# A change to a kernel

A Trainium2 kernel in raw Bass. Each change is traced through the code before it is run; then its result is given, and at the end why.

## The inputs

From the reference program:

~~~python
D_MODEL = 1024
BATCH = 1
SEQ = 256
DEPTH = 2
ATT_GROUPS = ((128, 1), (512, 4), (2048, 16))
HEADS_PER_GROUP = 4
N_ATT_HEADS = HEADS_PER_GROUP * len(ATT_GROUPS)
ATT_HEAD_DIM = 64
ATT_WIDTH = N_ATT_HEADS * ATT_HEAD_DIM
ATT_OUT_WIDTH = HEADS_PER_GROUP * ATT_HEAD_DIM
BLOCK = 128
ALIBI_MAX = 8.0
NEG_INF = -1e30
RET_HEADS = 8
RET_KEY_DIM = 64
RET_VAL_DIM = 128
RET_QK_WIDTH = RET_HEADS * RET_KEY_DIM
RET_V_WIDTH = RET_HEADS * RET_VAL_DIM
RET_CHUNK = 128
ROPE_BASE = 10000.0
D_FF = 2816
N_EXPERTS = 8
TOP_K = 2
EPS = 1e-6
IN_SIZES = (ATT_WIDTH, ATT_WIDTH, ATT_WIDTH, RET_QK_WIDTH, RET_QK_WIDTH, RET_V_WIDTH, RET_V_WIDTH, D_MODEL, D_MODEL)
IN_COLS = sum(IN_SIZES)
IN_SPLIT_POINTS = tuple(int(v) for v in np.cumsum(IN_SIZES)[:-1])
kernel_name = 'hybrid_dilated_retention_moe_block'
_drawn_inputs = setup_inputs
def setup_inputs(seed: int = 0) -> dict:
    key = jax.random.key(seed)
    ks = jax.random.split(key, 24)
    n_dense = (DEPTH + 1) // 2
    n_moe = DEPTH // 2
    f32 = jnp.float32
    def w(k, shape, fan_in):
        return jax.random.normal(k, shape, f32) * (fan_in ** -0.5)
    def gain(k, shape):
        return 1.0 + 0.05 * jax.random.normal(k, shape, f32)
    def bias(k, shape, scale):
        return scale * jax.random.normal(k, shape, f32)
    D = D_MODEL
    return {
        'x': jax.random.normal(ks[0], (BATCH, SEQ, D), f32),
        'c': jax.random.normal(ks[1], (BATCH, D), f32),
        'w_ada': w(ks[2], (DEPTH, D, 6 * D), D),
        'b_ada': bias(ks[3], (DEPTH, 6 * D), 0.02),
        'norm_pre_mix': gain(ks[4], (DEPTH, D)),
        'w_in': w(ks[5], (DEPTH, D, IN_COLS), D),
        'w_att_proj': w(ks[6], (DEPTH, ATT_OUT_WIDTH, D), ATT_OUT_WIDTH),
        'w_ret_proj': w(ks[7], (DEPTH, RET_V_WIDTH, D), RET_V_WIDTH),
        'w_mix_out': w(ks[8], (DEPTH, D, D), D),
        'norm_post_mix': gain(ks[9], (DEPTH, D)),
        'norm_pre_ffn': gain(ks[10], (DEPTH, D)),
        'w_ffn_gate': w(ks[11], (n_dense, D, D_FF), D),
        'w_ffn_up': w(ks[12], (n_dense, D, D_FF), D),
        'w_ffn_down': w(ks[13], (n_dense, D_FF, D), D_FF),
        'w_router': w(ks[14], (n_moe, D, N_EXPERTS), D),
        'b_router': bias(ks[15], (n_moe, N_EXPERTS), 0.01),
        'w_exp_gate': w(ks[16], (n_moe, N_EXPERTS, D, D_FF), D),
        'w_exp_up': w(ks[17], (n_moe, N_EXPERTS, D, D_FF), D),
        'w_exp_down': w(ks[18], (n_moe, N_EXPERTS, D_FF, D), D_FF),
        'norm_post_ffn': gain(ks[19], (DEPTH, D)),
    }
def setup_inputs(seed=0):
    import zlib
    import numpy as np
    out = dict(_drawn_inputs(seed))
    spreads = {}
    factors = {'b_router': 8.0}
    for name, (base, spread) in spreads.items():
        noise = np.random.default_rng([zlib.crc32(name.encode()), seed]).standard_normal(out[name].shape)
        drawn = base * np.exp(spread * noise) if base else spread * noise
        out[name] = __import__('jax').numpy.asarray(drawn.astype(out[name].dtype))
    for name, factor in factors.items():
        out[name] = (out[name] * factor).astype(out[name].dtype)
    return out
~~~

## The kernel

This version passes the check below. Parts that the changes do not touch are left out, as marked.

~~~python
from contextlib import ExitStack
import numpy as np
import concourse.bass as bass
from concourse import mybir
F32 = mybir.dt.float32
F32R = mybir.dt.float32r
I32 = mybir.dt.int32
U32 = mybir.dt.uint32
ALU = mybir.AluOpType
ACT = mybir.ActivationFunctionType
AX = mybir.AxisListType.X
P = 128
EPS = 1e-6
INVALID = 1e33
D, T, LAYERS = 1024, 256, 2
TILES = T // P
KD = D // P
HG, GROUPS, DH = 4, 3, 64
HEADS = HG * GROUPS
RH, RDK, RDV = 8, 64, 128
FF = 2816
EXPERTS = 8
GF = FF // 256
# ... lines 24 to 26 left out
VA, QR, KR, VR, GR, GA, GB = 0, 768, 1280, 1792, 2816, 3840, 4864
WIN_GROUPS = 15
# ... lines 29 to 31 left out
PASS = 3 * GF
# ... lines 33 to 63 left out
FIRST = {}
# ... lines 65 to 67 left out
NUMBER = {n: m for m, n in enumerate(PRODUCTS)}
M_STATIC = len(PRODUCTS)
WIN_M = [NUMBER[FIRST[("win", l)]] for l in range(LAYERS)]
ATT_M = [NUMBER[FIRST[("att", l)]] for l in range(LAYERS)]
FFN_M = NUMBER[FIRST[("gu", 0)]]
WIN_SLABS = 2 * WIN_GROUPS - 1
ATT_FROM, TURN_FROM, RET_FROM = 10, 20, 24
TR_H, TR_RQ, TR_ATT, TR_RET, TR_MIX, TR_H2 = 0, 4, 8, 9, 13, 17
TR_LAYER = 21
BACK = 4
SLOPES = [2.0 ** (-8.0 * (h + 1) / HEADS) for h in range(HEADS)]
LOG_GAMMA = [float(np.log1p(-(2.0 ** (-5.0 - h)))) for h in range(RH)]
def slab_slots():
    slot, before, use, last, count, at, was = [], [], [], {}, {}, 0, False
    f0, f1 = PRODUCTS[FFN_M], PRODUCTS[FFN_M + PASS - 1]
    for n in range(N_STATIC):
# ... lines 84 to 93 left out
        last[j] = n
    return slot, before, use, last, count
SLOT, BEFORE, USE, LAST_USER, USES = slab_slots()
def host_constants():
# ... lines 98 to 108 left out
    half = RDK // 2
# ... lines 110 to 114 left out
    ident = np.eye(P, dtype=np.float32)
    iota = np.tile(np.arange(P, dtype=np.float32)[None], (P, 1))
    before = (np.arange(P)[:, None] < np.arange(P)[None]).astype(np.float32)
    perm = np.concatenate([ident, np.ones((P, P), np.float32), iota, before], 1)
    return np.ascontiguousarray(mix, np.float32), np.ascontiguousarray(perm, np.float32)
def slab_rows(w, kind, l, a, b):
# ... lines 121 to 124 left out
    elif kind == "win":
        last = a == WIN_GROUPS - 1
        v = chunks(w["w_in"][l], 0 if last else 4 * b, KD if last else 4, slice(a * 512, min((a + 1) * 512, IN_COLS)))
    elif kind in ("att", "ret", "mix"):
# ... lines 129 to 140 left out
        for k, (kind, g, h) in enumerate(FFN_ORDER):
            experts[e * PASS + k] = slab_rows(one, kind, 1, g, h)
    return stream, experts
def hybrid_block_kernel(nc, x, c_cols, b_ada, stream, experts, gain_cols, post_mix, post_ffn, w_router, b_router,
                        mix_table, perm_table, out):
    with ExitStack() as ctx:
        def sb(name, shape, dt=F32, where=ctx):
            return where.enter_context(nc.sbuf_tensor(name, shape, dt))
        def sem(name):
            return ctx.enter_context(nc.semaphore(name))
# ... lines 151 to 153 left out
        X = sb("X", [P, TILES, D])
        G = sb("G", [P, 2, D])
        acc0 = sb("acc0", [P, D])
        xt_hi = sb("xt_hi", [P, KD, T], F32R)
        xt_lo = sb("xt_lo", [P, KD, T], F32R)
        perm = sb("perm", [P, 4, P])
        ident, ones, iota, earlier = (perm[:, i, :] for i in range(4))
        c_sb = sb("c_sb", [P, KD])
        c_act = sb("c_act", [P, KD])
        gains = sb("gains", [P, LAYERS * 2, KD])
        shift = sb("shift", [P, LAYERS * 2, KD])
        scale = sb("scale", [P, LAYERS * 2, KD])
        ssum = sb("ssum", [P, TILES])
# ... lines 167 to 172 stand in the diff
        mixer = ExitStack()
        qkT = sb("qkT", [P, HEADS, T], where=mixer)
        qT, kT = qkT[:, 0:HEADS // 2, :], qkT[:, HEADS // 2:, :]
# ... lines 176 to 190 left out
        r_sum = sb("r_sum", [P, TILES, RH], where=mixer)
        r_var, r_std = (v[:, :, :, :].rearrange("p g h t -> p (g h t)")[:, 0:TILES * RH].rearrange("p (t h) -> p t h", t=TILES)
                        for v in (lse, den))
        nat = sb("nat", [P, TILES, NAT_COLS], where=mixer)
        xn_mix = nat[:, 0, 0:TILES * D].rearrange("p (t d) -> p t d", t=TILES)
# ... lines 196 to 198 left out
        scratch = qkT[:, 0:4, :].rearrange("p c n -> p (c n)")
        mixer.close()
        h_nat = sb("h_nat", [P, TILES, D])
        y_sum = sb("y_sum", [P, TILES, D])
        act_s, act_m = h_tmp[:, 0, :, :], h_tmp[:, 1, :, :]
        aT_hi = sb("aT_hi", [P, TILES, 256], F32R)
        aT_lo = sb("aT_lo", [P, TILES, 256], F32R)
# ... lines 206 to 213 left out
        gate = sb("gate", [P, TILES, 2])
# ... lines 215 to 221 left out
        hT = y_sum[:, :, :].rearrange("p t (k n) -> p (t k) n", n=T)
# ... lines 223 to 229 left out
        bank = [ctx.enter_context(nc.psum_tensor(f"ps{i}", [P, 2, 512], F32)) for i in range(4)]
        def ps(i):
            return bank[i // 2][:, i % 2, :]
        def pair(i):
            return bank[i][:, :, :].rearrange("p b n -> p (b n)")
        slab_in = [sem(f"slab_in{j}") for j in range(FFN_SLOTS)]
        hi_done, lo_done, pe_done = sem("hi_done"), sem("lo_done"), sem("pe_done")
        in_x, in_c, in_small, in_router, in_table, in_gain, in_bias = (
            sem("in_x"), sem("in_c"), sem("in_small"), sem("in_router"), sem("in_table"), [sem("in_gain0"), sem("in_gain1")], [sem("in_bias0"), sem("in_bias1")])
# ... lines 239 to 244 stand in the diff
        rot_done = sem("rot_done")
        sc_psum, sm_ready, p_ready, pT_psum, pT_ready, pv_psum, og_done = (
            sem(n) for n in ("sc_psum", "sm_ready", "p_ready", "pT_psum", "pT_ready", "pv_psum", "og_done"))
        ln_ready, lse_ready, ex_ready, att_ready = sem("ln_ready"), sem("lse_ready"), sem("ex_ready"), sem("att_ready")
        rs_psum, dec_ready, rp_ready, ro_psum, ro_done = (
            sem(n) for n in ("rs_psum", "dec_ready", "rp_ready", "ro_psum", "ro_done"))
        sq_ready, silu_ready = sem("sq_ready"), sem("silu_ready")
        gates_ready, ret_ready, mrg_att, mrg_ready = sem("gates_ready"), sem("ret_ready"), sem("mrg_att"), sem("mrg_ready")
        x_done = sem("x_done")
        s_ready, a_ready, aT_psum, aT_hi_ready, aT_ready = (
            sem(n) for n in ("s_ready", "a_ready", "aT_psum", "aT_hi_ready", "aT_ready"))
        lg_psum, bd_ready, e2_ready, route_ready, rank_psum, routed = (
            sem(n) for n in ("lg_psum", "bd_ready", "e2_ready", "route_ready", "rank_psum", "routed"))
# ... lines 258 to 260 left out
        y_ready, back_psum, y_added, allw_ready = sem("y_ready"), sem("back_psum"), sem("y_added"), sem("allw_ready")
# ... lines 262 to 316 left out
        def _(pool):
            steps = [0]
            def link(ins):
                steps[0] += 1
                ins.then_inc(pool_step, 1)
                pool.wait_ge(pool_step, steps[0])
# ... lines 323 to 333 left out
            for l in range(LAYERS):
# ... lines 335 to 337 left out
                for t in range(TILES):
                    cos, sin = (trig[:, t, s:s + 1, :].to_broadcast([P, RH, 32]) for s in range(2))
                    for at in (QR, KR):
# ... lines 341 to 347 left out
                        ins = pool.tensor_tensor(v[:, :, 1, :], r[2], r[3], ALU.add)
# ... lines 349 to 362 left out
        def _(act):
# ... lines 364 to 366 left out
            def ahead(m):
                while split[0] <= min(m, M_STATIC - 1):
# ... lines 369 to 371 left out
                    if k >= SPLIT_SLOTS:
                        act.wait_ge(pe_done, k - SPLIT_SLOTS + 1)
                    high(SLOT[n], k)
                    split[0] += 1
            def tr_high(step, dst, src=None):
                if src is None:
# ... lines 378 to 392 stand in the diff
                if (kind, h) == ("gu", 1):
                    act.wait_ge(pe_done, m0 + (k + 1))
                    if not (isinstance(group0, int) and group0 + g == 0):
                        act.wait_ge(a_ready, group0 + g)
                    act.activation(act_s[:, 0:tiles, :], v, ACT.Silu).then_inc(s_ready, 1)
                if ((kind, h) == ("gu", 0) and g > 0) or (kind, g) == ("dn", GF - 2):
# ... lines 399 to 401 left out
                    act.activation(aT_hi[:, 0:tiles, :], v, ACT.Copy).then_inc(aT_hi_ready, 1)
            def expert_split(k, m0, uses):
                j = k % FFN_SLOTS
                act.wait_ge(slab_in[j], uses + 16 * (USES.get(j, 0) + k // FFN_SLOTS + 1))
                act.wait_ge(pe_done, m0 + (k - SPLIT_SLOTS + 1))
                high(j, M_STATIC + k)
            act.wait_ge(in_c, 16)
            act.activation(c_act[:, :], c_sb[:, :], ACT.Silu).then_inc(c_ready, 1)
# ... lines 410 to 419 stand in the diff
                    act.wait_ge(tr_mod, 4 * 2 * l + s + 1)
                    tr_high(tr + TR_H + s, xt_hi[:, 2 * s:2 * s + 2, :], h_tmp[:, s % 2, :, :])
                def win_out(s):
# ... lines 423 to 425 left out
                    act.wait_ge(pe_done, WIN_M[l] + s + 1)
                    src = bank[g % 2][:, 0, :]
                    if g < QK_GROUPS:
                        dst = qkT[:, 4 * g:4 * g + 2, :].rearrange("p c n -> p (c n)")
# ... lines 430 to 448 left out
                for s in range(WIN_SLABS):
# ... lines 450 to 456 left out
                    if RET_FROM <= s < RET_FROM + RH // 2:
                        p = s - RET_FROM
                        for i in head_pair(p):
                            if RH * l + i >= 2:
                                act.wait_ge(rp_ready, RH * l + i - 1)
                            act.activation(decay[:, i % 2, :], rel, ACT.Exp, scale=LOG_GAMMA[i]).then_inc(dec_ready, 1)
                    if s == RET_FROM + 1:
                        act.wait_ge(lse_ready, l + 1)
                        act.activation(coef[:, :, :, :], lse[:, :, :, :], ACT.Exp).then_inc(ex_ready, 1)
                act.wait_ge(ev_act, WIN_GROUPS * (l + 1))
                act.wait_ge(ev_dve, WIN_GROUPS * (l + 1))
                for t in range(TILES):
# ... lines 469 to 480 stand in the diff
                for s in range(4):
                    tr_high(tr + TR_MIX + s, xt_hi[:, 2 * s:2 * s + 2, :])
                ahead(ATT_M[l] + 10)
# ... lines 484 to 494 stand in the diff
                    tr_high(tr + TR_H2 + s, xt_hi[:, 2 * s:2 * s + 2, :], src)
                if l == 0:
# ... lines 497 to 513 stand in the diff
                    dst = xg_hi[:, 4 * i:4 * i + 4, :].rearrange("p k n -> p (k n)")
                    act.activation(dst, ps(2 + i), ACT.Copy).then_inc(xg_hi_ready, 1)
            act.wait_ge(routed, 1)
            gathered_high(0)
            with act.Fori(0, EXPERTS) as e:
# ... lines 519 to 522 left out
                def expert(tiles):
                    turned = 3 if tiles == TILES else 6
                    for k in range(PASS):
                        expert_split(k + 2, m0, uses)
                        ffn_task(k, tiles, m0, group0)
                        if k == turned:
                            act.wait_ge(pkT_psum, e + 1)
                            act.activation(pickT[:, :], ps(7)[:, 0:T], ACT.Copy).then_inc(pkT_ready, 1)
# ... lines 531 to 533 left out
                    expert(TILES)
                with act.Else():
                    expert(1)
# ... lines 537 to 545 stand in the diff
                whi = w_hi[:, m_at % SPLIT_SLOTS, col:col + width]
                wlo = w_lo[:, m_at % SPLIT_SLOTS, col:col + width]
                for o, (xh, xl) in zip(outs, xs):
                    pe.matmul(o, xh, whi, start=first, stop=False)
                    pe.matmul(o, xh, wlo, start=False, stop=False)
                    ins = pe.matmul(o, xl, whi, start=False, stop=last)
                return ins
            def xt(t, k):
# ... lines 554 to 559 stand in the diff
                for i in range(2):
                    k = 2 * q + i
                    for half in range(2):
# ... lines 563 to 565 left out
                ins.then_inc(pe_done, 1)
            def turn(step, blocks):
                if step >= 2:
                    pe.wait_ge(tr_done, step if turn_bank(step) == turn_bank(step - 1) else step - 1)
                for i, src in enumerate(blocks):
                    ins = pe.transpose(ps(turn_bank(step))[:, i * P:(i + 1) * P], src, ident)
                ins.then_inc(tr_psum, 1)
            def turn_all(step0, src):
                for s in range(4):
                    turn(step0 + s, [src(t, 2 * s + kk) for kk in range(2) for t in range(TILES)])
# ... lines 576 to 587 left out
            def ffn(tiles, m_at, ready, group_value, x_of, after=None, sum_under=None):
                for k, (kind, g, h) in enumerate(FFN_ORDER):
# ... lines 590 to 592 left out
                    if kind == "gu":
                        for kk in range(4):
                            kc = 4 * h + kk
                            ins = product([ps(2 * (g % 2) + t) for t in range(tiles)],
                                          [x_of(t, kc) for t in range(tiles)], m_at + k, kk * 512, 512, kc == 0, kc == KD - 1)
                    else:
# ... lines 599 to 608 stand in the diff
                        if sum_under:
                            sum_under(k, q)
                        for t in range(tiles):
                            for i in range(2):
                                ins = pe.transpose(ps(2 * (q % 2) + t)[:, i * P:(i + 1) * P],
                                                   act_m[:, t, i * P:(i + 1) * P], ident)
# ... lines 615 to 620 stand in the diff
                for s in range(4):
                    if l == 0 and s % 2 == 0:
                        mod_sum(s // 2, ps(0)[:, 0:KD])
# ... lines 624 to 751 left out
                for q in range(4):
                    rows_slab(m + 1 + q, q, KD, tr + TR_RET + q)
                for s in range(4):
# ... lines 755 to 764 stand in the diff
                            pe.wait_ge(tr_done, tr + TR_H2 + 2 * k + 2)
                        if k - 3 in MOD_AFTER_FFN:
                            pe.wait_ge(mod_done, MOD_AFTER_FFN[k - 3] + 1)
                        slab_ready(FFN_M + k)
                    def sum_under(k, q):
# ... lines 770 to 782 stand in the diff
            member = [route[:, t, 0, 0:EXPERTS] for t in range(TILES)]
            pe.matmul(ps(0)[:, 0:EXPERTS], earlier, member[0], start=True, stop=True)
            pe.matmul(ps(1)[:, 0:EXPERTS], ones, member[0], start=True, stop=False)
            pe.matmul(ps(1)[:, 0:EXPERTS], earlier, member[1], start=False, stop=True)
            pe.matmul(ps(2)[0:1, 0:EXPERTS], ones[:, 0:1], member[0], start=True, stop=False)
            pe.matmul(ps(2)[0:1, 0:EXPERTS], ones[:, 0:1], member[1], start=False, stop=True).then_inc(rank_psum, 1)
# ... lines 789 to 795 left out
                    ins.then_inc(xg_psum, 1)
            def back(i):
                t, half = divmod(i, 2)
                pe.matmul(ps(6 + i % 2), pickT[:, t * P:(t + 1) * P], y_one[:, half * 512:(half + 1) * 512],
                          start=True, stop=True).then_inc(back_psum, 1)
            pe.wait_ge(routed, 1)
            pe.wait_ge(tr_done, 2 * TR_LAYER + BACK)
            pe.wait_ge(pick_ready, 2)
            gather()
            with pe.Fori(0, EXPERTS) as e:
                n0 = pe.snap(e * PASS + N_STATIC)
                group0 = pe.snap(e * GF + GF)
                count = pe.value_load(counts[0:1, bass.ds(e, 1)], min_val=0, max_val=T)
                def ready(k):
                    if k == 0:
                        pe.wait_ge(xg_ready, e * 2 + 2)
                    if k == 4:
                        pe.wait_ge(y_ready, e * 3 + 3)
                    pe.wait_ge(lo_done, n0 + (k + 1))
                def after(k):
# ... lines 816 to 844 left out
            pe.wait_ge(y_ready, EXPERTS * 3 + 3)
            for i in range(4):
                if i == 2:
                    pe.wait_ge(y_added, EXPERTS * 4 + 6)
# ... lines 849 to 855 stand in the diff
                dve.wait_ge(dve_step, steps[0])
            def low(j, at):
                a = at % SPLIT_SLOTS
                dve.tensor_tensor(w_lo[:, a, :], raw(j), w_hi[:, a, :].bitcast(F32), ALU.subtract).then_inc(lo_done, 1)
            def accumulate(n):
# ... lines 861 to 866 left out
                for i in range(2):
                    k = 2 * q + i
                    ins = dve.scalar_tensor_tensor(acc(m), raw(SLOT[n])[:, i * D:(i + 1) * D], c_act[:, k:k + 1], acc(m),
# ... lines 870 to 876 left out
            def ahead(m):
                while gone[0] <= PRODUCTS[min(m, M_STATIC - 1)]:
# ... lines 879 to 883 left out
                        low(SLOT[n], NUMBER[n])
                    gone[0] += 1
            def tr_low(step, hi, lo, src):
# ... lines 887 to 898 stand in the diff
                    if s == 4:
                        tr_low(step0 + 3, xt_hi[:, 6:8, :], xt_lo[:, 6:8, :], dst[3])
                        break
                    step = step0 + s
                    dve.wait_ge(tr_psum, step + 1)
                    if keep is None and s >= 2:
                        dve.wait_ge(tr_done, step - 1)
# ... lines 906 to 913 left out
            def plain(step0, steps_n):
                for s in range(steps_n):
                    src = ps(turn_bank(step0 + s)).rearrange("p (c n) -> p c n", c=2)
                    tr_low(step0 + s, xt_hi[:, 2 * s:2 * s + 2, :], xt_lo[:, 2 * s:2 * s + 2, :], src)
            def mod_in(m, at=None):
# ... lines 919 to 923 left out
                    dve.tensor_copy(shift[:, j, :], at).then_inc(mod_done, 1)
                elif a % 3 == 1:
                    dve.scalar_tensor_tensor(scale[:, j, :], at, 1.0, gains[:, j, :], ALU.add, ALU.mult).then_inc(mod_done, 1)
# ... lines 927 to 941 stand in the diff
                if (kind, h) == ("gu", 1):
                    dve.wait_ge(s_ready, group0 + (g + 1))
                    if not (isinstance(group0, int) and group0 + g == 0):
                        dve.wait_ge(aT_psum, group0 + g)
                    v = bank[g % 2][:, 0:tiles, 256:512]
                    dve.tensor_tensor(act_m[:, 0:tiles, :], act_s[:, 0:tiles, :], v, ALU.mult).then_inc(a_ready, 1)
# ... lines 948 to 956 left out
            norm = 0
            for l in range(LAYERS):
                tr = TR_LAYER * l
                if l == 0:
                    for n in range(7):
# ... lines 962 to 969 stand in the diff
                dve.wait_ge(mod_done, 2 if l == 0 else 10)
                modulated(2 * l, tr + TR_H, None)
                def win_out(s):
# ... lines 973 to 975 left out
                    dve.wait_ge(pe_done, WIN_M[l] + s + 1)
                    src = bank[g % 2][:, 1, :]
                    if g < QK_GROUPS:
                        cb = 4 * g + 2
                        dst = qkT[:, cb:cb + 2, :].rearrange("p c n -> p (c n)")
# ... lines 981 to 1006 left out
                def group_weights(part):
                    if part == 0:
# ... lines 1009 to 1013 left out
                        for g in range(GROUPS):
                            ins = dve.tensor_tensor(lse[:, g, :, :], lse[:, g, :, :], top[:, :, :], ALU.subtract)
                            ins.then_inc(lse_ready, 1) if g == GROUPS - 1 else link(ins)
                        link(dve.reciprocal(den[:, :, :, :], den[:, :, :, :]))
                    if part == 1:
# ... lines 1019 to 1023 left out
                        for g in range(GROUPS):
                            ins = dve.tensor_tensor(coef[:, g, :, :], coef[:, g, :, :], top[:, :, :], ALU.mult)
                            if g == GROUPS - 1:
                                link(ins)
                    if part == 2:
                        dve.wait_ge(og_done, GROUPS * (l + 1))
                        for g in range(GROUPS):
                            for t in range(TILES):
                                v = og[:, g, t, :].rearrange("p (h n) -> p h n", h=HG)
                                w = coef[:, g, :, t:t + 1].to_broadcast([P, HG, DH])
                                ins = dve.tensor_tensor(v, v, w, ALU.mult)
# ... lines 1035 to 1037 left out
                def retention(p):
                    if 1 <= p <= RH // 2:
                        dve.wait_ge(ro_psum, RH // 2 * l + p)
                        j = 2 * (p - 1)
                        dst = nat[:, :, QR + j * RDV:QR + (j + 2) * RDV].rearrange("p t (h n) -> p t h n", h=2)
# ... lines 1043 to 1061 left out
                for s in range(WIN_SLABS):
# ... lines 1063 to 1070 left out
                    if TURN_FROM <= s < TURN_FROM + 4:
                        i = s - TURN_FROM
                        dst, at = ((qrT, 2 * i) if i < 2 else (krT, 2 * i - 4))
                        step = tr + TR_RQ + i
                        dve.wait_ge(tr_psum, step + 1)
                        dve.tensor_scalar(dst[:, at:at + 2, :].rearrange("p c n -> p (c n)"), ps(7),
                                          1.0 if i < 2 else RDK ** -0.5, None, ALU.mult).then_inc(tr_done, 1)
                    if s >= RET_FROM:
                        retention(s - RET_FROM)
                        if s - RET_FROM < 3:
                            group_weights(s - RET_FROM)
# ... lines 1082 to 1090 stand in the diff
                    for h in range(RH):
                        v = nat[:, t, QR + h * RDV:QR + (h + 1) * RDV]
                        ins = dve.scalar_tensor_tensor(v, v, r_sum[:, t, h:h + 1], nat[:, t, GR + h * RDV:GR + (h + 1) * RDV],
# ... lines 1094 to 1096 left out
                dve.wait_ge(pe_done, m + 1)
                dve.wait_ge(gates_ready, TILES * (l + 1))
                for t in range(TILES):
                    v = nat[:, t, GA:GA + D]
                    ins = dve.tensor_tensor(v, v, pair(t), ALU.mult)
# ... lines 1102 to 1106 left out
                for half in range(2):
                    v, w = (nat[:, :, at + half * 512:at + (half + 1) * 512] for at in (GA, GB))
                    for t in range(TILES):
                        ins = dve.tensor_tensor(w[:, t, :], w[:, t, :], ps(2 * t + half), ALU.mult)
                    link(ins)
                    for t in range(TILES):
                        ins = dve.tensor_tensor(v[:, t, :], v[:, t, :], w[:, t, :], ALU.add)
                    ins.then_inc(mrg_ready, 1)
                plain(tr + TR_MIX, 4)
                ahead(m + 10)
# ... lines 1117 to 1126 stand in the diff
                    modulated(2 * l + 1, tr + TR_H2, None)
                    for k in range(PASS):
                        ahead(FFN_M + k + 2)
                        ffn_task(k, TILES, 0)
                        if k in MOD_AFTER_FFN:
# ... lines 1132 to 1141 stand in the diff
            link(dve.memset(route[:, :, :, :], 0.0))
            link(dve.tensor_copy(best_f[:, :, :], best_i[:, :, :]))
            dve.tensor_tensor(gate[:, :, 0], best[:, :, 1], best[:, :, 0], ALU.subtract).then_inc(bd_ready, 1)
# ... lines 1145 to 1147 left out
            for t in range(TILES):
                ins = dve.tensor_tensor(route[:, t, 0, 0:EXPERTS], one_hot[:, t, 0, :], one_hot[:, t, 1, :], ALU.add)
# ... lines 1150 to 1163 left out
            def pick_expert(e, value):
# ... lines 1165 to 1167 left out
                for t in range(TILES):
                    dve.tensor_scalar(pick[:, t, :], iota, route_e[:, t, 1:2], route_e[:, t, 0:1],
                                      ALU.is_equal, ALU.mult).then_inc(pick_ready, 1)
            def gathered_low(value):
                for i in range(2):
                    dve.wait_ge(xg_hi_ready, value + (i + 1))
                    hi, lo = (b[:, 4 * i:4 * i + 4, :].rearrange("p k n -> p (k n)") for b in (xg_hi, xg_lo))
                    dve.tensor_tensor(lo, ps(2 + i), hi.bitcast(F32), ALU.subtract).then_inc(xg_ready, 1)
            pick_expert(0, 0)
            dve.wait_ge(tr_psum, 2 * TR_LAYER + BACK)
            dve.memset(y_sum[:, :, :], 0.0).then_inc(y_added, 4)
            dve.wait_ge(y_added, 4)
            dve.memset(y_one, 0.0).then_inc(y_ready, 1)
            dve.memset(pickT[:, :], 0.0).then_inc(y_ready, 2)
            gathered_low(0)
            with dve.Fori(0, EXPERTS) as e:
# ... lines 1184 to 1189 left out
                def add_back(i):
                    t, half = divmod(i, 2)
# ... lines 1192 to 1209 left out
                with dve.If(count > P):
# ... lines 1211 to 1213 left out
                    for t in range(TILES):
                        dve.scalar_tensor_tensor(y_sum[:, t, :], pair(2 + t), all_w[:, t:t + 1], y_sum[:, t, :],
                                                 ALU.mult, ALU.add).then_inc(y_ready, 1)
                    dve.memset(y_one, 0.0).then_inc(y_ready, 1)
                with dve.Else():
                    expert(1)
            for i in range(4):
                t, half = divmod(i, 2)
# ... lines 1222 to 1229 stand in the diff
    from concourse import mybir as _mybir
    from concourse.bass_utils import run_bass_kernel_spmd as _run
    mix_table, perm_table = host_constants()
# ... lines 1233 to 1251 left out
~~~

## The check

Each version is built for the chip and then run in the instruction-level simulator with its race detector on. The run must end, and the outputs must be finite and agree with the reference within bounds. A version can fail by a data race, a semaphore race, a deadlock, NaN or inf, wrong values, a read of memory that it has not written, or a refusal by the build. The simulator fills memory that was never written with NaN and refuses most reads of bytes that still belong to an earlier tile.

## Change 1, to the kernel above

~~~diff
--- before.py
+++ after.py
@@ -167,6 +167,7 @@
         var = sb("var", [P, TILES])
         std = sb("std", [P, TILES])
         rstd = sb("rstd", [P, TILES])
+        idle = sb("idle", [P, 8])
         h_tmp = sb("h_tmp", [P, 2, 2, T])
         router_w = sb("router_w", [P, KD, EXPERTS])
         router_b = sb("router_b", [P, EXPERTS])
@@ -239,6 +240,7 @@
         dve_step, act_step, pool_step = sem("dve_step"), sem("act_step"), sem("pool_step")
         c_ready, acc_zero, acc_ready, mod_psum, mod_done = (
             sem(n) for n in ("c_ready", "acc_zero", "acc_ready", "mod_psum", "mod_done"))
+        tile_done, r_var_ready, r_std_ready = sem("tile_done"), sem("r_var_ready"), sem("r_std_ready")
         ss_ready, var_ready, std_ready, xn_ready = sem("ss_ready"), sem("var_ready"), sem("std_ready"), sem("xn_ready")
         tr_psum, tr_mod, tr_hi, tr_done = sem("tr_psum"), sem("tr_mod"), sem("tr_hi"), sem("tr_done")
         ev_act, ev_dve = sem("ev_act"), sem("ev_dve")
@@ -378,15 +380,27 @@
                     act.wait_ge(tr_psum, step + 1)
                     src = ps(turn_bank(step))
                 act.activation(dst, src, ACT.Copy).then_inc(tr_hi, 1)
-            def sum_squares(srcs, after=-1):
+            def roots(k, srcs, ready):
                 for t, src in enumerate(srcs):
-                    if after >= 0:
-                        act.wait_ge(x_done, after + t + 1)
-                    junk = xt_hi[:, 4 * t:4 * t + 4, :].rearrange("p k n -> p (k n)")
+                    ready(t)
+                    junk = (h_tmp[:, :, :, :].rearrange("p a b n -> p (a b n)") if t == 0 else
+                            xt_hi[:, 0:4, :].rearrange("p k n -> p (k n)"))
                     act.activation(junk, src, ACT.Square, accum_out=ssum[:, t:t + 1]).then_inc(ss_ready, 1)
-            def root(k):
-                act.wait_ge(var_ready, k + 1)
-                act.activation(std[:, :], var[:, :], ACT.Sqrt).then_inc(std_ready, 1)
+                    act.wait_ge(var_ready, TILES * k + t + 1)
+                    act.activation(std[:, t:t + 1], var[:, t:t + 1], ACT.Sqrt).then_inc(std_ready, 1)
+            def table_in(func, i):
+                act.activation(idle[:, i:i + 1], c_sb[:, 0:1], func, scale=0.0)
+            def product_rows(last):
+                def ready(t):
+                    if t == 0:
+                        act.wait_ge(tile_done, tile_sums[0] + 1)
+                        tile_sums[0] += 1
+                    else:
+                        act.wait_ge(pe_done, last + 1)
+                return ready
+            def added(n):
+                return lambda t: act.wait_ge(x_done, n + t + 1)
+            tile_sums = [0]
             def ffn_task(k, tiles, m0, group0):
                 kind, g, h = FFN_ORDER[k]
                 v = bank[g % 2][:, 0:tiles, 0:256]
@@ -410,10 +424,8 @@
             norm = 0
             for l in range(LAYERS):
                 tr = TR_LAYER * l
-                if l == 0:
-                    act.wait_ge(in_x, 16)
-                sum_squares([X[:, t, :] for t in range(TILES)], 2 * TILES * l - TILES)
-                root(norm); norm += 1
+                x_tiles = [X[:, t, :] for t in range(TILES)]
+                roots(norm, x_tiles, added(2 * TILES * l - TILES) if l else lambda t: act.wait_ge(in_x, 16)); norm += 1
                 if l == 0:
                     ahead(WIN_M[l])
                 for s in range(4):
@@ -469,12 +481,12 @@
                     v = nat[:, t, GR:GR + D]
                     act.activation(v, v, ACT.Silu).then_inc(silu_ready, 1)
                 tr_high(tr + TR_ATT, xt_hi[:, 0:2, :])
-                act.wait_ge(var_ready, norm + 1)
-                act.activation(r_std[:, :, :], r_var[:, :, :], ACT.Sqrt).then_inc(std_ready, 1)
-                norm += 1
+                act.wait_ge(r_var_ready, l + 1)
+                act.activation(r_std[:, :, :], r_var[:, :, :], ACT.Sqrt).then_inc(r_std_ready, 1)
                 for t in range(TILES):
                     v = nat[:, t, GA:GA + 2 * D]
                     act.activation(v, v, ACT.Sigmoid).then_inc(gates_ready, 1)
+                table_in(ACT.Sqrt, l)
                 for s in range(4):
                     tr_high(tr + TR_RET + s, xt_hi[:, 2 * s:2 * s + 2, :])
                 ahead(ATT_M[l] + 6)
@@ -484,11 +496,10 @@
                 if l == LAYERS - 1:
                     for k in range(2):
                         expert_split(k, M_STATIC, 0)
-                act.wait_ge(pe_done, ATT_M[l] + 9)
-                sum_squares([pair(t) for t in range(TILES)])
-                root(norm); norm += 1
-                sum_squares([X[:, t, :] for t in range(TILES)], 2 * TILES * l)
-                root(norm); norm += 1
+                roots(norm, [pair(t) for t in range(TILES)], product_rows(ATT_M[l] + 8)); norm += 1
+                roots(norm, x_tiles, added(2 * TILES * l)); norm += 1
+                if l == LAYERS - 1:
+                    table_in(ACT.Exp, 3)
                 for s in range(4):
                     act.wait_ge(tr_mod, 4 * (2 * l + 1) + s + 1)
                     src = h_tmp[:, s % 2, :, :] if l == 0 else hT[:, 2 * s:2 * s + 2, :]
@@ -497,17 +508,18 @@
                     for k in range(PASS):
                         ahead(FFN_M + k + 2)
                         ffn_task(k, TILES, FFN_M, 0)
-                    act.wait_ge(pe_done, FFN_M + PASS)
-                    sum_squares([pair(2 + t) for t in range(TILES)])
-                    root(norm); norm += 1
+                        if k == PASS - 3:
+                            table_in(ACT.Sqrt, 2)
+                    roots(norm, [pair(2 + t) for t in range(TILES)], product_rows(FFN_M + PASS - 1)); norm += 1
             for s in range(4):
                 step = 2 * TR_LAYER + s
                 act.wait_ge(tr_psum, step + 1)
                 src = ps(6 + step % 2).rearrange("p (k t n) -> p k t n", k=2, t=TILES)
                 dst = h_nat[:, :, 2 * s * P:(2 * s + 2) * P].rearrange("p t (k n) -> p k t n", k=2)
                 act.activation(dst, src, ACT.Copy).then_inc(tr_done, 1)
-            act.wait_ge(bd_ready, 1)
-            act.activation(gate[:, :, 1], gate[:, :, 0], ACT.Exp).then_inc(e2_ready, 1)
+                if s == 1:
+                    act.wait_ge(bd_ready, 1)
+                    act.activation(gate[:, :, 1], gate[:, :, 0], ACT.Exp).then_inc(e2_ready, 1)
             def gathered_high(value):
                 for i in range(2):
                     act.wait_ge(xg_psum, value + (i + 1))
@@ -537,9 +549,9 @@
                     act.wait_ge(pe_done, m0 + PASS)
                     act.wait_ge(sw_ready, e + 1)
                     act.activation(y_one, pair(2), ACT.Copy, scale=slot_w[:, 0:1]).then_inc(y_ready, 3)
-            act.wait_ge(y_added, 4 * (EXPERTS + 2))
-            sum_squares([y_sum[:, t, :] for t in range(TILES)])
-            root(norm)
+            table_in(ACT.Sqrt, 4)
+            roots(norm, [y_sum[:, t, :] for t in range(TILES)],
+                  lambda t: act.wait_ge(y_added, 4 * (EXPERTS + 1) + 2 * (t + 1)))
         @block.tensor
         def _(pe):
             def product(outs, xs, m_at, col, width, first, last):
@@ -554,6 +566,15 @@
                 return xt_hi[:, k, t * P:(t + 1) * P], xt_lo[:, k, t * P:(t + 1) * P]
             def slab_ready(m):
                 pe.wait_ge(lo_done, PRODUCTS[m] + 1)
+            def last_rows(k_xs, m, bank0):
+                for t in range(TILES):
+                    for i in range(2):
+                        for half in range(2):
+                            ins = product([ps(bank0 + 2 * t + half)], [k_xs(t, i)], m, i * 1024 + half * 512, 512,
+                                          False, i == 1)
+                    if t == 0:
+                        ins.then_inc(tile_done, 1)
+                ins.then_inc(pe_done, 1)
             def rows_slab(m, q, total, step):
                 pe.wait_ge(tr_done, step + 1)
                 slab_ready(m)
@@ -599,10 +620,15 @@
                         pe.wait_ge(aT_ready, group_value + (g + 1))
                         for i in range(2):
                             xs = [(aT_hi[:, t, i * P:(i + 1) * P], aT_lo[:, t, i * P:(i + 1) * P]) for t in range(tiles)]
+                            if sum_under and g == GF - 1:
+                                continue
                             for half in range(2):
                                 ins = product([ps(4 + 2 * t + half) for t in range(tiles)], xs, m_at + k,
                                               i * 1024 + half * 512, 512, g == 0 and i == 0, g == GF - 1 and i == 1)
-                    ins.then_inc(pe_done, 1)
+                    if sum_under and (kind, g) == ("dn", GF - 1):
+                        last_rows(lambda t, i: (aT_hi[:, t, i * P:(i + 1) * P], aT_lo[:, t, i * P:(i + 1) * P]), m_at + k, 4)
+                    else:
+                        ins.then_inc(pe_done, 1)
                     if (kind == "gu" and h == 0 and g > 0) or (kind == "dn" and g == GF - 2):
                         q = g - 1 if kind == "gu" else GF - 1
                         pe.wait_ge(a_ready, group_value + (q + 1))
@@ -615,6 +641,16 @@
                         ins.then_inc(aT_psum, 1)
                     if after:
                         after(k)
+            def logits_of(s):
+                if s == 0:
+                    pe.wait_ge(in_router, 32)
+                pe.wait_ge(tr_mod, 4 * (2 * LAYERS - 1) + s + 1)
+                for k in (2 * s, 2 * s + 1):
+                    for t in range(TILES):
+                        ins = pe.matmul(ps(4 + t)[:, 0:EXPERTS], hT[:, k, t * P:(t + 1) * P], router_w[:, k, :],
+                                        start=(k == 0), stop=(k == KD - 1))
+                if s == 3:
+                    ins.then_inc(lg_psum, 1)
             pe.wait_ge(in_small, 16 * 2)
             for l in range(LAYERS):
                 tr = TR_LAYER * l
@@ -755,10 +791,19 @@
                     pe.wait_ge(mrg_ready, 2 * l + s // 2 + 1)
                     turn(tr + TR_MIX + s, [nat[:, t, GA + (2 * s + kk) * P:GA + (2 * s + kk + 1) * P]
                                            for kk in range(2) for t in range(TILES)])
-                for q in range(4):
+                for q in range(3):
                     rows_slab(m + 5 + q, q, KD, tr + TR_MIX + q)
+                pe.wait_ge(tr_done, tr + TR_MIX + 4)
+                slab_ready(m + 8)
+                last_rows(lambda t, i: xt(t, 6 + i), m + 8, 0)
                 pe.wait_ge(xn_ready, 2 * TILES * l + 2 * TILES)
-                turn_all(tr + TR_H2, lambda t, k: h_nat[:, t, k * P:(k + 1) * P])
+                for s in range(4):
+                    turn(tr + TR_H2 + s, [h_nat[:, t, (2 * s + kk) * P:(2 * s + kk + 1) * P]
+                                          for kk in range(2) for t in range(TILES)])
+                    if l == LAYERS - 1 and s:
+                        logits_of(s - 1)
+                if l == LAYERS - 1:
+                    logits_of(3)
                 if l == 0:
                     def dense_ready(k):
                         if k < 2:
@@ -770,13 +815,6 @@
                         if k in MOD_AFTER_FFN:
                             mod_sum(MOD_AFTER_FFN[k], ps(2 * (q % 2))[:, 256:256 + KD])
                     ffn(TILES, FFN_M, dense_ready, 0, xt, sum_under=sum_under)
-            pe.wait_ge(tr_done, TR_LAYER + TR_H2 + 4)
-            pe.wait_ge(in_router, 32)
-            for t in range(TILES):
-                for k in range(KD):
-                    ins = pe.matmul(ps(4 + t)[:, 0:EXPERTS], hT[:, k, t * P:(t + 1) * P], router_w[:, k, :],
-                                    start=(k == 0), stop=(k == KD - 1))
-                ins.then_inc(lg_psum, 1)
             for s in range(4):
                 turn(2 * TR_LAYER + s, [hT[:, 2 * s + kk, t * P:(t + 1) * P] for kk in range(2) for t in range(TILES)])
             pe.wait_ge(route_ready, 1)
@@ -849,7 +887,7 @@
                 back(i)
         @block.vector
         def _(dve):
-            steps, gone, highs, sums = [0], [0], [0], [0]
+            steps, gone, highs = [0], [0], [0]
             def link(ins):
                 steps[0] += 1
                 ins.then_inc(dve_step, 1)
@@ -887,12 +925,11 @@
                 dve.wait_ge(tr_hi, highs[0] + 1)
                 highs[0] += 1
                 dve.tensor_tensor(lo, src, hi.bitcast(F32), ALU.subtract).then_inc(tr_done, 1)
-            def variance(k):
-                sums[0] += TILES
-                dve.wait_ge(ss_ready, sums[0])
-                dve.tensor_scalar(var[:, :], ssum[:, :], 1.0 / D, EPS, ALU.mult, ALU.add).then_inc(var_ready, 1)
-                dve.wait_ge(std_ready, k + 1)
-                link(dve.reciprocal(rstd[:, :], std[:, :]))
+            def variance(k, t):
+                dve.wait_ge(ss_ready, TILES * k + t + 1)
+                dve.tensor_scalar(var[:, t:t + 1], ssum[:, t:t + 1], 1.0 / D, EPS, ALU.mult, ALU.add).then_inc(var_ready, 1)
+                dve.wait_ge(std_ready, TILES * k + t + 1)
+                link(dve.reciprocal(rstd[:, t:t + 1], std[:, t:t + 1]))
             def modulated(which, step0, keep):
                 dst = [h_tmp[:, s % 2, :, :] if keep is None else keep[:, 2 * s:2 * s + 2, :] for s in range(4)]
                 for s in range(5):
@@ -927,15 +964,17 @@
                 else:
                     dve.wait_ge(in_gain[a // 3], 16 * (l + 1))
                     dve.tensor_tensor(G[:, a // 3, :], pair(3), G[:, a // 3, :], ALU.mult).then_inc(mod_done, 1)
-            def add_norm(l, which, srcs, tmp):
+            def add_norm(k, l, which, srcs, tmp):
                 for t in range(TILES):
+                    variance(k, t)
                     if t:
                         dve.wait_ge(x_done, 2 * TILES * l + TILES * which + t)
                     link(dve.scalar_tensor_tensor(tmp, srcs[t], rstd[:, t:t + 1], G[:, which, :], ALU.mult, ALU.mult))
                     dve.tensor_tensor(X[:, t, :], X[:, t, :], tmp, ALU.add).then_inc(x_done, 1)
                 dve.wait_ge(x_done, 2 * TILES * l + TILES * (which + 1))
-            def normed(dst):
+            def normed(k, dst):
                 for t in range(TILES):
+                    variance(k, t)
                     dve.tensor_scalar(dst[:, t, :], X[:, t, :], rstd[:, t:t + 1], None, ALU.mult).then_inc(xn_ready, 1)
             def ffn_task(k, tiles, group0):
                 kind, g, h = FFN_ORDER[k]
@@ -962,8 +1001,7 @@
                         accumulate(n)
                     mod_in(0, ps(0)[:, 0:KD])
                     gone[0] = 7
-                variance(norm); norm += 1
-                normed(xn_mix)
+                normed(norm, xn_mix); norm += 1
                 if l == 0:
                     ahead(WIN_M[l])
                     mod_in(1, ps(0)[:, 0:KD])
@@ -1082,9 +1120,8 @@
                 plain(tr + TR_ATT, 1)
                 retention(RH // 2 + 1)
                 dve.wait_ge(dve_step, steps[0])
-                dve.tensor_scalar(r_var[:, :, :], r_sum[:, :, :], 1.0 / RDV, EPS, ALU.mult, ALU.add).then_inc(var_ready, 1)
-                dve.wait_ge(std_ready, norm + 1)
-                norm += 1
+                dve.tensor_scalar(r_var[:, :, :], r_sum[:, :, :], 1.0 / RDV, EPS, ALU.mult, ALU.add).then_inc(r_var_ready, 1)
+                dve.wait_ge(r_std_ready, l + 1)
                 link(dve.reciprocal(r_sum[:, :, :], r_std[:, :, :]))
                 for t in range(TILES):
                     dve.wait_ge(silu_ready, TILES * l + t + 1)
@@ -1117,10 +1154,8 @@
                 if l == LAYERS - 1:
                     for k in range(2):
                         expert_split(k, M_STATIC)
-                variance(norm); norm += 1
-                add_norm(l, 0, [pair(t) for t in range(TILES)], scratch)
-                variance(norm); norm += 1
-                normed(h_nat)
+                add_norm(norm, l, 0, [pair(t) for t in range(TILES)], scratch); norm += 1
+                normed(norm, h_nat); norm += 1
                 if l == LAYERS - 1:
                     modulated(2 * l + 1, tr + TR_H2, hT)
                 else:
@@ -1132,10 +1167,9 @@
                             g = FFN_ORDER[k][1]
                             q = g - 1 if k < PASS - 2 else GF - 1
                             mod_in(MOD_AFTER_FFN[k], ps(2 * (q % 2))[:, 256:256 + KD])
-                    variance(norm); norm += 1
-                    add_norm(l, 1, [pair(2 + t) for t in range(TILES)], h_nat[:, 0, :])
+                    add_norm(norm, l, 1, [pair(2 + t) for t in range(TILES)], h_nat[:, 0, :]); norm += 1
             for t in range(TILES):
-                dve.wait_ge(lg_psum, t + 1)
+                dve.wait_ge(lg_psum, 1)
                 link(dve.tensor_tensor(logits[:, t, :], ps(4 + t)[:, 0:EXPERTS], router_b[:, :], ALU.add))
                 link(dve.max(best[:, t, :], logits[:, t, :]))
                 link(dve.max_index(best_i[:, t, :], best[:, t, :], logits[:, t, :]))
@@ -1222,8 +1256,7 @@
                 dve.wait_ge(back_psum, EXPERTS * 4 + i + 1)
                 y = y_sum[:, t, half * 512:(half + 1) * 512]
                 dve.tensor_tensor(y, y, ps(6 + i % 2), ALU.add).then_inc(y_added, 1)
-            variance(norm)
-            add_norm(LAYERS - 1, 1, [y_sum[:, t, :] for t in range(TILES)], h_nat[:, 0, :])
+            add_norm(norm, LAYERS - 1, 1, [y_sum[:, t, :] for t in range(TILES)], h_nat[:, 0, :])
 def kernel(**inputs):
     import numpy as _np
     import concourse.bacc as _bacc
~~~

### Trace

1. The hunks, in order.
 - `idle` [P, 8] in SBUF: 32 bytes per partition.
 - New semaphores: `tile_done`, `r_var_ready`, `r_std_ready`.
 - ACT: `roots` replaces `sum_squares`/`root`, per tile; junk is `h_tmp` for t=0 and `xt_hi[:, 0:4]` for t=1. Adds `table_in`, `product_rows`, `added`.
 - ACT call sites: layer start, retention root on its own pair, post-mix, pre-FFN, post-FFN, final. The gate Exp moves after s == 1 of the BACK copies.
 - PE: `last_rows` (tile 0 first), used by the last mix slab and the last dense `dn` slab.
 - PE: `logits_of(s)` interleaved with the TR_H2 turns of layer 1. The old logits block is removed, with `pe.wait_ge(tr_done, TR_LAYER + TR_H2 + 4)`.
 - DVE: `variance(k, t)` per column, called in `add_norm` and `normed`; `lg_psum` waits become 1.

2. Do the per-tile counts agree? Norms run k=0 (layer 0 pre-mix), 1, 2, 3 (post-FFN), 4, 5, 6, then 7 at the end, on both engines. ACT increments `ss_ready` and `std_ready` once per tile; DVE waits `TILES * k + t + 1`: 1, 2 at k=0; 7, 8 at k=3; 15, 16 at k=7. ACT waits the same values of `var_ready`. The retention root now uses `l + 1` on its own pair, so it leaves no offset. Reuse of `ssum`, `var` and `std` columns is ordered by the handshake and by the linked reciprocal.

3. Is the junk safe? `h_tmp` is 2·2·256 = 1024 elements, `xt_hi[:, 0:4]` 4·256 = 1024: both match D. `act_s`/`act_m` alias `h_tmp`. After the dense FFN, the Square for t=0 waits `tile_done`, which PE raises after its `act_m` transposes in program order, and PE matmuls complete in order. For t=1 the write to `xt_hi` waits `pe_done` ≥ last+1, past PE's last read in the mix slab. `roots` waits `var_ready` after each Square, so a following `tr_high` write to `xt_hi` is behind it. Closed.

4. Does reading `pair(0)` while PE writes `pair(1)` collide? In `last_rows` with bank0=0, tile 0 goes to banks 0, 1 and tile 1 to 2, 3; ACT and DVE take banks 0, 1 after `tile_done`. With bank0=4 the split is 4, 5 and 6, 7. `start` is False for both, correct since earlier slabs opened the groups. `tile_done` rises to 1 (layer 0 mix), 2 (FFN), 3 (layer 1 mix); `tile_sums` counts the same. DVE for t=1 follows `ss_ready`, which follows `pe_done`. Closed.

5. `added` and the final wait. At l=1 the start waits `x_done` 3, 4, the two increments of layer 0's second add. The final waits are `y_added` 38 and 40: 4 + 32 = 36 before the last loop, then one increment for each half, tile 0 first. Closed. `table_in` writes columns 0, 1, 2, 3, 4 of `idle`, reads `c_sb` after `in_c`, and takes Sqrt or Exp of 0. Closed.

6. Logits operands: `logits_of(s)` waits `tr_mod` ≥ 12+s+1, the same value ACT uses before reading `hT`. Banks 4 and 5 each hold one group, `start` only at k=0. Both DVE reads wait the single `lg_psum` increment on the last matmul. Moving the Exp to s==1 needs only `bd_ready`, which DVE reaches from logits without any BACK copy; no cycle follows.

7. What did the removed `tr_done` wait hold? It evaluates to 21 + 17 + 4 = 42: every DVE increment for steps 0 to 41. BACK steps 42 to 45 are incremented by another engine: `act.activation(dst, src, ACT.Copy).then_inc(tr_done, 1)`. With the wait, all DVE increments preceded all ACT ones. What remains in `turn` is `step if turn_bank(step) == turn_bank(step - 1) else step - 1`. The definition of `turn_bank` is left out; ACT reads `ps(6 + step % 2)` for 42 to 45, so 42 is bank 6 and 43 bank 7. TR_RQ reads `ps(7)` on every step, which accounts for the equal-bank arm.

8. Trace of the end of TR_H2 in layer 1, steps 38 to 41. DVE's last iterations: it writes `dst[3]`, raises `tr_mod` to 16, then at s == 4 calls `tr_low(step0 + 3, ...)`, which waits `tr_hi` and raises `tr_done` for step 41. PE: `logits_of(3)` passes on `tr_mod` ≥ 16, then turn(42). If step 41 is in bank 7, by the same alternation, turn(42) waits only `tr_done` ≥ 41, met by steps 0 to 40. PE raises `tr_psum` to 43.

9. ACT meanwhile finishes `tr_high` for step 41, raising `tr_hi`, then waits `tr_psum` ≥ 43, copies bank 6 and increments `tr_done`. DVE's `tr_low` for step 41 needs that same `tr_hi`. Is there any edge between the ACT copy and that subtract? ACT waits on PE's turn(42), which needs `tr_done` 41 and `tr_mod` 16, both before DVE's subtract. DVE's subtract waits on nothing from PE. So neither precedes the other.

10. PE then issues turn(43): banks 7 and 6 differ, so it waits `tr_done` ≥ 42. From 41, that value is met either by DVE's step-41 increment or by ACT's step-42 increment. Is bytes' safety affected? Bank 7's old contents were read by DVE before `tr_mod` 16, so the transpose overwrites nothing live; the fault is in the counting. Turn(44) waits 43 for bank 6: reaching 43 requires both increments, since ACT's next copy needs turn(43) and may also contribute before DVE's, so 43 too can be met by different sets.

11. Weighing. Deadlock, values and unwritten reads found no support. Riskiest otherwise is the per-tile Square beside PE's tile 1, closed by separate bank pairs. The one open item is the `tr_done` wait for step 43, met by two unordered increments from DVE and ACT once the wait for 42 is gone. This stands unless `turn_bank(41)` equals bank 6, which the printed alternation argues against. The forecast is a semaphore race.

Verdict before the run: it fails with a semaphore race (chance of passing: 17 in 100).

### Result

The version failed with a semaphore race.

~~~text
SemaphoreRace: Activation (I-1694) increments semaphore 141:tr_done from 42 to 43 and is not ordered after PE (I-6290)'s wait for it >= 42, which can be met by DVE (I-9362) (incremented it to 42) and also by this update: on hardware the wait may pass after either.
~~~

## Trying a fix

Steps 9 to 11 found it: PE (I-6290)'s wait for 42 is turn(43)'s, DVE (I-9362) is step 41's subtract, Activation (I-1694) step 42's copy. The repair restores the removed `tr_done` wait, now after the logits and ahead of turn(42).

~~~diff
--- before.py
+++ after.py
@@ -816,4 +816,5 @@
                             mod_sum(MOD_AFTER_FFN[k], ps(2 * (q % 2))[:, 256:256 + KD])
                     ffn(TILES, FFN_M, dense_ready, 0, xt, sum_under=sum_under)
+            pe.wait_ge(tr_done, TR_LAYER + TR_H2 + 4)
             for s in range(4):
                 turn(2 * TR_LAYER + s, [hT[:, 2 * s + kk, t * P:(t + 1) * P] for kk in range(2) for t in range(TILES)])
~~~

PE waits for 21 + 17 + 4 = 42 before turn(42), so all DVE increments precede every ACT copy of BACK. ACT's step to 43 then follows both that wait and the increments turn(43) counts. DVE's last subtract needs only `tr_hi`, which ACT raises without turn(42), so no cycle forms. The logits stay interleaved. The remaining risk is a second race that the first message hid, for instance in the new junk buffers. Chance of passing: 88 in 100.

The patched version passed the check.

The run confirms that holding turn(42) until step 41's subtract is counted clears the race; the patched version was not run on a chip. The wait cures the ambiguous count and leaves the logits interleaved. It gives up the overlap of turn(42) with that subtract. Another place would be an ACT wait for 42 ahead of its first BACK copy, not run. That turn(43) waits `step - 1` rests on the left-out `turn_bank`, but agrees with the message.

## Why change 1 failed

The rule: where all increments of the semaphore are equal, as `tr_done`'s are here, for a wait for at least a count, an increment that the wait did not count must be ordered after the wait or after the increments that it counted. It comes from how the race detector judges counting semaphores. Before the change, the deleted PE wait put all of DVE's `tr_done` increments ahead of ACT's first one.

A chip is likely unharmed: `logits_of(3)` waits `tr_mod` 16, after DVE has filled `hT` from the bank, and step 41's `tr_low` reads `dst[3]` in SBUF. Every later count still includes the needed ACT copy. Parts of `modulated` and `turn_bank` are left out.

The trace in hindsight. Steps 7 to 10 decided it. Step 10 is false where it says "reaching 43 requires both increments": 41 earlier ones plus ACT's for steps 42 and 43 also make 43, as its own next clause partly concedes. Its finding that bank 7 holds nothing live agrees with the printed `tr_mod` wait. The bank alternation in steps 7, 8 and 11 was inferred, `turn_bank` being left out; the first result settles the doubt, since the race needs turn(42) to pass before DVE's increment. The recounts 42, 16, 38 and 40 hold.

To carry over. When a change removes a wait that looks like a data guard, check whether it also separated two engines' increments of one counting semaphore, and ask of each later wait which increments can meet it.
